# A change to a kernel

A Trainium2 kernel in raw Bass. Each change is traced through the code before it is run; then its result is given, and at the end why.

## The inputs

From the reference program:

~~~python
D_MODEL = 1024
BATCH = 1
SEQ = 256
DEPTH = 2
N_MIXERS = 2
N_EVEN = (DEPTH + 1) // 2
N_ODD = DEPTH // 2
N_MOD = 6
POOL_WINDOWS = (2, 4, 8, 16)
N_POOL_GROUPS = len(POOL_WINDOWS)
POOL_GROUP_DIM = D_MODEL // N_POOL_GROUPS
N_HEADS = 8
HEAD_DIM = D_MODEL // (2 * N_HEADS)
V_HEAD_DIM = 2 * HEAD_DIM
LAMBDA_VEC_INIT_STD = 0.1
N_BUCKETS = 32
MAX_DISTANCE = 128
Q_BLOCK = 128
D_FF = ((8 * D_MODEL // 3 + 255) // 256) * 256
N_EXPERTS = 8
TOP_K = 2
D_FF_EXPERT = 7 * D_MODEL // 2
EPS = 1e-6
kernel_name = "hybrid_pool_diffattn_moe_trunk"
_drawn_inputs = setup_inputs
def setup_inputs(seed: int = 0) -> dict:
    key = jax.random.key(seed)
    ks = jax.random.split(key, 17)
    f32 = jnp.float32
    D = D_MODEL
    nrm = lambda k, shape, fan_in: jax.random.normal(k, shape, f32) * (fan_in ** -0.5)
    return {
        "x": jax.random.normal(ks[0], (BATCH, SEQ, D), f32),
        "c": jax.random.normal(ks[1], (BATCH, D), f32),
        "w_mod": nrm(ks[2], (DEPTH, D, N_MOD * D), D) * 0.5,
        "b_mod": 0.01 * jax.random.normal(ks[3], (DEPTH, N_MOD * D), f32),
        "norm_g": 1.0 + 0.05 * jax.random.normal(ks[4], (DEPTH, 4, D), f32),
        "pool_w": nrm(ks[5], (N_EVEN, N_POOL_GROUPS, POOL_GROUP_DIM, POOL_GROUP_DIM), POOL_GROUP_DIM),
        "pool_scale": 1.0 + 0.1 * jax.random.normal(ks[6], (N_EVEN, D), f32),
        "w_qkv": nrm(ks[7], (N_ODD, D, 3 * D), D),
        "w_o": nrm(ks[8], (N_ODD, D, D), D),
        "subln_g": 1.0 + 0.05 * jax.random.normal(ks[9], (N_ODD, V_HEAD_DIM), f32),
        "lambda_vecs": LAMBDA_VEC_INIT_STD * jax.random.normal(ks[10], (N_ODD, 4, HEAD_DIM), f32),
        "rel_bias": 0.5 * jax.random.normal(ks[11], (N_BUCKETS, N_HEADS), f32),
        "ffn_w_gu": nrm(ks[12], (N_EVEN, D, 2 * D_FF), D),
        "ffn_w_down": nrm(ks[13], (N_EVEN, D_FF, D), D_FF),
        "w_router": nrm(ks[14], (N_ODD, D, N_EXPERTS), D),
        "moe_w_gu": nrm(ks[15], (N_ODD, N_EXPERTS, D, 2 * D_FF_EXPERT), D),
        "moe_w_down": nrm(ks[16], (N_ODD, N_EXPERTS, D_FF_EXPERT, D), D_FF_EXPERT),
    }
def setup_inputs(seed=0):
    import zlib
    import numpy as np
    out = dict(_drawn_inputs(seed))
    spreads = {}
    factors = {}
    for name, (base, spread) in spreads.items():
        noise = np.random.default_rng([zlib.crc32(name.encode()), seed]).standard_normal(out[name].shape)
        drawn = base * np.exp(spread * noise) if base else spread * noise
        out[name] = __import__('jax').numpy.asarray(drawn.astype(out[name].dtype))
    for name, factor in factors.items():
        out[name] = (out[name] * factor).astype(out[name].dtype)
    return out
~~~

## The kernel

This version passes the check below. Parts that the changes do not touch are left out, as marked.

~~~python
import math
from contextlib import ExitStack
import numpy as np
import concourse.bass as bass
from concourse import mybir
from concourse.alu_op_type import AluOpType as ALU
ACT = mybir.ActivationFunctionType
AX_X = mybir.AxisListType.X
F32 = mybir.dt.float32
F32R = mybir.dt.float32r
BF16 = mybir.dt.bfloat16
I32 = mybir.dt.int32
U32 = mybir.dt.uint32
P = 128
D = 1024
S = 256
T = S // P
# ... lines 18 to 20 left out
WINDOWS = (2, 4, 8, 16)
NH = 8
HD = 64
N_BUCKETS = 32
MAX_DISTANCE = 128
FF = 2816
NE = 8
FE = 3584
LAMBDA_INIT = 0.8 - 0.6 * math.exp(-0.3 * 1)
NEG = -3.0e38
RAW = 6
SPL = 3
UNIT = 2048
FC = 256
NCF = FF // FC
FCE = 1792
NCE = FE // FCE
# ... lines 38 to 45 stand in the diff
    return sum(g != 2 for g, _ in HEAD[:r + 1])
FFN_MODS = [[], [(1, 0, 0), (1, 0, 1)], [(1, 0, 2), (1, 0, 3)], [(1, 1, 0), (1, 1, 1)], [(1, 1, 2), (1, 1, 3)],
            [(0, 5, 0), (0, 5, 1)], [(0, 5, 2), (0, 5, 3)], [(1, 2, 0), (1, 2, 1)], [(1, 2, 2), (1, 2, 3), (1, 3, 0)],
            [(1, 3, 1), (1, 3, 2), (1, 3, 3)]]
QKV_MODS = [[], [(1, 4, 0), (1, 4, 1)], [(1, 4, 2), (1, 4, 3)], [(1, 5, 0), (1, 5, 1)], [(1, 5, 2), (1, 5, 3)], []]
QKV_ORDER = (4, 0, 1, 2, 3, 5)
R_FFN, Q_FFN = len(HEAD), 0
def raw_loads(r):
    return 32 * (r // RAW + 1 - (r >= RAW + WIDE))
def finished(r):
    return r - R_FFN + 1
HT_PARTS = KC
EDGE = max(WINDOWS)
MIX_ORDER = (1, 0)
BAND = P + EDGE
def ffn_steps():
    r, q, n, steps = R_FFN + 2, 2, 0, []
# ... lines 63 to 66 left out
FFN_STEPS, R_LAST_DOWN, Q_LAST_DOWN, N_QKV_MODS = ffn_steps()
# ... lines 68 to 81 left out
ROW = [[0, 1, 2, 3, 4, 5], [6, 0, 1, 2, 3, 4]]
# ... lines 83 to 93 left out
def done_rank(l, g):
    return sum((b % 3 == 0) == (g % 3 == 0)
               for a in range(l + 1) for b in ROW_ORDER[a] if row_rank(a, b) <= row_rank(l, g))
def shape_constants():
# ... lines 98 to 100 left out
    consts[:, 2] = np.triu(np.ones((P, P)), 1)
# ... lines 102 to 127 left out
def build_trunk(nc, x, c, w_mod, b_mod, norm_g, pool_w, pool_scale, w_qkv, w_o, subln_g, lambda_vecs,
# ... lines 129 to 135 left out
    with ExitStack() as ctx:
        def sb(name, shape, dt=F32):
            return ctx.enter_context(nc.sbuf_tensor(name, shape, dt))
        def sem(name):
            return ctx.enter_context(nc.semaphore(name))
# ... lines 141 to 143 left out
        raw = sb("raw", [P, RAW, UNIT])
# ... lines 145 to 159 left out
        tmp = sb("tmp", [P, 2304])
# ... lines 161 to 185 left out
        ident, ones, before, slots = (consts[:, i, :] for i in range(4))
# ... lines 187 to 193 left out
        sg = tmp[:, 0:512]
        actf = tmp[:, 512:1024]
        act_3 = act_in[:, :].rearrange("p (g j) -> p g j", g=GROUPS)
        sel = tmp[:, 1024:1280].rearrange("p (t s) -> p t s", t=T)
        rt = tmp[:, 1792:2304]
        wr_wide = tmp[:, 1280:1536].rearrange("p (k e) -> p k e", k=KC)
        parts = [tmp[:, 1536:1664], tmp[:, 1664:1792], tmp[:, 512:640]]
# ... lines 201 to 212 left out
        rows = early("rows", [P, 7, D])
        scr = early("scr", [P, 6 * D])
        ysb = early("ysb", [P, T, D])
        gain = early("gain", [P, 2, D])
# ... lines 217 to 227 left out
        o_lo = [whx0[:, :]] + [wlo[:, (Q_WO + i) % SPL, :] for i in range(SPL)]
        halves = rows[:, :, :].rearrange("p r d -> p (r d)")
        ring = [raw[:, (R_MOE + i) % RAW, :] for i in range(RAW)] + [halves[:, 5 * D:7 * D]]
        for i in range(SPL):
            ring += [ring_w[:, h * SPL + (Q_WO + i) % SPL, :] for h in range(2)]
        ring += [halves[:, 0:2 * D], halves[:, 2 * D:4 * D], scr[:, 0:2 * D]]
        ring = [slot[:, 0:UNIT_E] for slot in ring]
        pool_m = scr[:, 0:4 * P].rearrange("p (g s) -> p g s", g=4)
        pool_band = act_in[:, 0:4 * (BAND + EDGE)].rearrange("p (g s) -> p g s", g=4)
        poolw = scr[:, 1536:3584].rearrange("p (g c e) -> p g c e", g=4, c=2)
        onehot = scr[0:N_BUCKETS, 3584:3840]
        relb = scr[0:N_BUCKETS, 3840:3848]
        bias_row = scr[0:NH, 3848:3848 + S + P]
        lamv = scr[:, 4352:4608].rearrange("p (v d) -> p v d", v=4)
        lamj = scr[:, 4608:4672]
        mcol = scr[0:9 * KC, 4672:4672 + P]
# ... lines 244 to 250 stand in the diff
        moe_out = scr[:, 2048:4096].rearrange("p (t d) -> p t d", t=T)
        y_rows = scr[:, 4096:4096 + 256 * GROUPS]
        chosen = scr[:, 4864:5376]
        chosen_t = chosen.rearrange("p (s i t) -> p i t s", i=2, t=T)
        choice = scr[:, 5376:6144].rearrange("p (g s) -> p g s", g=GROUPS)
        hg = hs[:, 0, 0:256 * GROUPS]
        pooled_t = ysb[:, :, :].rearrange("p t (k s) -> p (t k) s", s=S)
        bias_t = ysb[:, :, :].rearrange("p t (k s) -> p (t k) s", s=S)
        att_s = [tmp[:, 768 * b:768 * b + 768].rearrange("p (c k) -> p c k", c=2) for b in range(3)]
        att_at = [gain[:, 0, 384 * b:384 * b + 384] for b in range(2)]
        junk = gain[:, 0, 768:1024].rearrange("p (t e) -> p t e", t=T)
        ps = ctx.enter_context(nc.psum_tensor("ps", [P, 8, 512], F32))
        def bank(b, n=512):
            return ps[:, b, 0:n]
        VALUE_BANK = (5, 5, 5, 5, 5, 6, 7, 5)
        def head_row(g):
            i = HEAD_ORDER.index(g)
            return rows[:, 3, 256 * i:256 * i + 256]
        def head_slot(r):
            i = r - RAW
            if 0 <= i < WIDE:
                return ring_w[:, i, :], slot_loaded[i], 32
            return raw[:, r % RAW, :], raw_loaded[r % RAW], raw_loads(r)
# ... lines 274 to 289 left out
        def turned_bank(b):
            return bank(2 + b % 2)
        raw_loaded = [sem(f"raw_loaded{i}") for i in range(RAW)]
        head_done = sem("head_done")
        gate_done = sem("gate_done")
        slot_loaded = [sem(f"slot_loaded{i}") for i in range(RING - RAW)]
        hi_ready = sem("hi_ready")
        unit_done = sem("unit_done")
        unit_used = sem("unit_used")
        x_loaded = sem("x_loaded")
        c_loaded = sem("c_loaded")
        consts_loaded = sem("consts_loaded")
        more_consts_loaded = sem("more_consts_loaded")
        pool_loaded = [sem(f"pool_loaded{i}") for i in range(2)]
        small_loaded = sem("small_loaded")
        lam_loaded = sem("lam_loaded")
# ... lines 306 to 315 stand in the diff
        first_hi = sem("first_hi")
        first_lo = sem("first_lo")
        mcol_loaded = sem("mcol_loaded")
        cols_ps = sem("cols_ps")
        cols_ready = sem("cols_ready")
        col_ps = sem("col_ps")
# ... lines 322 to 327 stand in the diff
        zeros_ready = sem("zeros_ready")
        silu_ready = sem("silu_ready")
        gemv = sem("gemv")
        row_ps = sem("row_ps")
        row_done = sem("row_done")
        shift_done = sem("shift_done")
        gated = sem("gated")
        scaled = sem("scaled")
        scale_folded = sem("scale_folded")
        ss_ready = sem("ss_ready")
        half_ready = sem("half_ready")
        half_ps = sem("half_ps")
        y_half = sem("y_half")
        tile_half = sem("tile_half")
        shift_turned_ps = sem("shift_turned_ps")
        shift_turned = sem("shift_turned")
# ... lines 344 to 353 left out
        x_done = sem("x_done")
# ... lines 355 to 415 left out
        e_act = sem("e_act")
        e_turned = sem("e_turned")
        y_ps = sem("y_ps")
        y_left = sem("y_left")
        y_right = sem("y_right")
        out_ready = sem("out_ready")
        stored_half = sem("stored_half")
        scat_ps = sem("scat_ps")
        scat_done = sem("scat_done")
        sum_done = sem("sum_done")
        stored = sem("stored")
        ring_loaded = [raw_loaded[(R_MOE + i) % RAW] for i in range(RAW)] + slot_loaded
        def loads_at(m):
            i = m % RING
            return 16 * (m // RING + 1) + (raw_loads(R_MOE + i) - 32 if i < RAW else 32 * (i < RAW + WIDE))
        block = ctx.enter_context(nc.Block())
# ... lines 432 to 439 stand in the diff
                    if HEAD[u][0] == 2:
                        sp.wait_ge(gate_done, u + 1 - summed(u))
                    else:
                        sp.wait_ge(head_done, summed(u))
                if r >= R_FFN + RAW:
                    sp.wait_ge(unit_done, finished(r - RAW))
                dst, landed, _ = head_slot(r)
                for view, src in halves(dst):
                    sp.dma_start(view, src).then_inc(landed, 16)
            def mod_unit(l, g, pair):
                def halves(dst):
                    for kk in range(2):
                        yield (dst[:, kk * D:(kk + 1) * D],
                               w_mod[l].rearrange("(p k) f -> p k f", k=KC)[:, pair * 2 + kk, g * D:(g + 1) * D])
                return halves
            def gu_unit(w, width, chunk, kh):
# ... lines 456 to 475 left out
            for r, (g, pair) in enumerate(HEAD):
                load(r, 0, mod_unit(0, g, pair))
# ... lines 478 to 484 left out
            for s, r, _, mods, _ in FFN_STEPS:
# ... lines 486 to 498 left out
            def experts(ps_no):
                u0 = ps_no * NE * EXPERT_UNITS
                def unit(m, e, later, last, src):
                    i = m % RING
                    if ps_no == 0 and m < RING and not last:
                        if i < RAW:
                            sp.wait_ge(unit_done, finished(R_MOE + i - RAW))
                        elif i == RAW:
                            sp.wait_ge(unit_used, Q_WO + 1)
                        elif i < RAW + 1 + 2 * SPL:
                            sp.wait_ge(unit_used, Q_WO + 2 + (i - RAW - 1) // 2)
                        elif i == RAW + 1 + 2 * SPL:
                            sp.wait_ge(gated, 2 * T + 2)
                        elif i == RAW + 2 + 2 * SPL:
# ... lines 513 to 553 left out
            over = experts(0)
            with sp.If(over > 0):
                for ps_no in range(1, ROUNDS):
                    experts(ps_no)
            rows_out = out[0].rearrange("(t p) d -> p t d", p=P)
            sp.wait_ge(out_ready, 2)
            sp.dma_start(rows_out[:, 0, :], xs[:, 0, :]).then_inc(stored, 16)
            sp.wait_ge(out_ready, 3)
            sp.dma_start(rows_out[:, 1, 0:512], xs[:, 1, 0:512]).then_inc(stored, 16)
            sp.wait_ge(stored, 16 * 2)
            sp.wait_ge(stored_half, 16)
        @block.gpsimd
        def _(pool):
            pool.dma_start(mcol[0:6 * KC, :], b_mod[0, :].rearrange("(r j) -> r j", j=P)).then_inc(mcol_loaded, 16)
            for i in range(3):
                pool.dma_start(mcol[(6 + i) * KC:(7 + i) * KC, :],
                               norm_g[i // 2, 2 * (i % 2), :].rearrange("(r j) -> r j", j=P)).then_inc(mcol_loaded, 16)
# ... lines 571 to 578 stand in the diff
            pool.memset(bias_row[:, S:S + P], NEG).then_inc(dist_ready, 1)
            pool.memset(minus_half[:, :], -0.5).then_inc(half_ready, 1)
            pool.memset(rows[:, 5, :], 0.0).then_inc(rows_zeroed, 1)
            pool.wait_ge(rows_zeroed, 2)
            pool.dma_start(rows[0:1, 5, :], b_mod[0:1, 5 * D:6 * D]).then_inc(bmod_loaded[1], 16)
            def next_gain(i, before):
                pool.wait_ge(row_done, done_rank(*before))
                pool.dma_start(gain[:, i % 2, :], norm_g[i // 4, i % 4, :].partition_broadcast(P)).then_inc(gain_loaded[i % 2], 16)
            def inverse_roots(i, col):
                for t in range(T):
                    cc = 4 * i + col + t
                    pool.wait_ge(ss_ready, cc + 1)
                    if cc in IN_HALVES:
                        pool.tensor_scalar(ss[:, cc:cc + 1], ss[:, cc:cc + 1], ss_half[:, cc - Y1[0]:cc - Y1[0] + 1], EPS,
                                           ALU.add, ALU.add).then_inc(ms_ready, 1)
                    else:
                        pool.tensor_scalar(ss[:, cc:cc + 1], ss[:, cc:cc + 1], EPS, None, ALU.add).then_inc(ms_ready, 1)
# ... lines 596 to 599 left out
            pool.wait_ge(wide_ready, 1)
            pool.wait_ge(pool_loaded[1], 16)
            for ch in range(2):
                pool.tensor_tensor(poolw[:, :, ch, :], poolw[:, :, ch, :], rows[:, 6, :].rearrange("p (g e) -> p g e", g=4),
# ... lines 604 to 606 left out
            pool.memset(rows[:, 0:3, :], 0.0).then_inc(rows_zeroed, 1)
            pool.memset(rows[:, 6, :], 0.0).then_inc(rows_zeroed, 1)
            pool.wait_ge(rows_zeroed, 4)
            pool.dma_start(rows[0:1, 0:3, :], b_mod[1:2, D:4 * D].rearrange("a (g d) -> a g d", d=D)).then_inc(bmod_loaded[2], 16)
            pool.dma_start(rows[0:1, 6, :], b_mod[1:2, 0:D]).then_inc(bmod_loaded[2], 16)
            pool.wait_ge(col_ps, 4)
            pool.memset(rows[:, 3:5, :], 0.0).then_inc(rows_zeroed, 1)
            pool.wait_ge(rows_zeroed, 5)
            pool.dma_start(rows[0:1, 3:5, :], b_mod[1:2, 4 * D:6 * D].rearrange("a (g d) -> a g d", d=D)).then_inc(bmod_loaded[3], 16)
# ... lines 616 to 636 left out
            for pair in range(4):
                pool.wait_ge(omse_ready, pair + 1)
                o4 = oss[:, 2 * pair:2 * pair + 2, :].rearrange("p h t -> p (h t)")
                pool.tensor_tensor(o4, o4, minus_half[:, 0:4], ALU.pow).then_inc(orstd_ready, 1)
            pool.wait_ge(o_ps, NH)
            pool.dma_start(gain[:, 0, :], norm_g[1, 2, :].partition_broadcast(P)).then_inc(gain_loaded[0], 16)
# ... lines 643 to 714 left out
        def _(act):
            def high(r, q, rounds=0, qo=0):
                act.wait_ge(raw_loaded[r % RAW], raw_loads(r) + 32 * rounds)
                if q >= SPL - 1:
                    act.wait_ge(unit_used, max(q - SPL + 1, 1) + qo)
                act.activation(whi[:, q % SPL, :], raw[:, r % RAW, :], ACT.Copy).then_inc(hi_ready, 1)
            def square_x(i, t):
                if i == 0:
                    act.wait_ge(x_loaded, 16)
                else:
                    act.wait_ge(x_done, T * (i - 1) + t + 1)
# ... lines 726 to 737 left out
                act.copy(head_row(g), ps[:, HEAD_BANK[g], 0:256]).then_inc(head_copied, 1)
            def finish_shift(l, g):
                act.wait_ge(row_ps, row_rank(l, g))
                b = ROW_BANK[l][g]
                act.copy(rows[:, ROW[l][g], :].rearrange("p (h d) -> p h d", h=2), ps[:, b:b + 2, :]).then_inc(shift_done, 1)
            act.wait_ge(c_loaded, 16)
            act.activation(silu_c[:, :], silu_c[:, :], ACT.Silu).then_inc(silu_ready, 1)
            def copy_wide(i, b, dst):
                act.wait_ge(wide_ps, i + 1)
                act.copy(dst.rearrange("p (h d) -> p h d", h=2), ps[:, b:b + 2, :]).then_inc(wide_ready, 1)
            for t in range(T):
                square_x(0, t)
            act.wait_ge(cols_ps, 1)
            act.copy(cols[:, :, :], ps[:, 6, 0:9 * KC].rearrange("p (i k) -> p i k", k=KC)).then_inc(cols_ready, 1)
            act.wait_ge(dist_ps, 1)
            act.activation(bias_row[:, 0:S], ps[0:NH, 5, 0:S], ACT.Copy, scale=HD ** 0.5).then_inc(dist_ready, 1)
            for t in range(T):
                normalize_tile(0, t)
            copy_wide(0, 2, rows[:, 6, :])
            copy_wide(1, 2, gain[:, 1, :])
            head_sum(1)
            act.wait_ge(col_ready, 1)
            for b in range(4):
                act.wait_ge(pooled_ps, b + 1)
                for k in (2 * b, 2 * b + 1):
                    act.activation(pooled_t[:, k, :], ps[:, 4 + b, (k % 2) * S:(k % 2) * S + S], ACT.Copy,
                                   scale=modc[:, 0, k:k + 1]).then_inc(pooled_ready, 1)
            square_mixed(1)
            head_sum(0)
            square_mixed(0)
            square_x(1, 0)
            square_x(1, 1)
            normalize_tile(1, 0)
            normalize_tile(1, 1)
            head_sum(4)
            act.wait_ge(gate_done, 4)
            act.wait_ge(head_done, summed(RAW + WIDE - 1))
            head_sum(3)
            def first_high(k):
                u, kk = divmod(k, 4)
                act.wait_ge(raw_loaded[(R_FFN + u) % RAW], raw_loads(R_FFN + u))
                part = slice(512 * kk, 512 * kk + 512)
                act.activation(whi[:, u, part], raw[:, (R_FFN + u) % RAW, part], ACT.Copy).then_inc(hi_ready if kk == 3 else first_hi, 1)
            def high_shifted(k):
                act.wait_ge(ht_v, k + 1)
                act.wait_ge(col_ready, 4)
# ... lines 784 to 793 left out
            for s, r, q, mods, _ in FFN_STEPS:
# ... lines 795 to 825 left out
            def square_residual(t):
# ... lines 827 to 829 left out
                act.wait_ge(x_done, T + t + 1)
# ... lines 831 to 864 left out
            def project_high(u):
                act.wait_ge(raw_loaded[(R_WO + u) % RAW], raw_loads(R_WO + u))
                if u:
                    act.wait_ge(unit_used, Q_WO - 3 + u)
                act.activation(o_hi[u], raw[:, (R_WO + u) % RAW, :], ACT.Copy).then_inc(hi_ready, 1)
# ... lines 870 to 881 left out
            def at_copy(h):
# ... lines 883 to 885 left out
                act.copy(att_at[h % 2], bank(4, 384)).then_inc(at_ready, 1)
# ... lines 887 to 925 left out
            def square_sum():
                act.wait_ge(x_done, T * 2 + 1)
# ... lines 928 to 936 left out
            def square_sum_halves():
# ... lines 938 to 940 left out
                act.wait_ge(x_done, T * 2 + 2)
# ... lines 942 to 949 left out
            def turned(t, b):
                act.wait_ge(ht_ps, 4 * 2 + 2 * t + b + 1)
                act.copy(ht32[:, 4 * b:4 * b + 4, t * P:t * P + P],
                         bank(2 * t + b).rearrange("p (k s) -> p k s", k=4)).then_inc(ht32_ready, 1)
# ... lines 954 to 958 left out
            act.wait_ge(row_done, done_rank(1, 4))
            turned_shift()
            parts_copied(0, bank(4, P))
# ... lines 962 to 965 left out
            parts_copied(2, bank(1, P))
# ... lines 967 to 970 left out
            def experts(ps_no):
                q0, j0, n0 = Q_MOE + ps_no * NE * EXPERT_UNITS, ps_no * NE, ps_no * NE * NCE
                b0 = ps_no * (NE - 1)
                def gathered_left():
                    act.wait_ge(g_ps, 1)
                    act.activation(g_t[:, 0:4, 0:CAP], by_slot(bank(3)), ACT.Copy).then_inc(g_hi, 1)
# ... lines 977 to 1030 left out
        def _(dve):
# ... lines 1032 to 1036 left out
            def low(r, q, rounds=0, qo=0):
                dve.wait_ge(hi_ready, q + 1 + qo)
                dve.tensor_tensor(wlo[:, q % SPL, :], raw[:, r % RAW, :], whi[:, q % SPL, :].bitcast(F32),
# ... lines 1040 to 1042 left out
            def gemv_unit(r, l, g, cols, n, rounds=0, ro=0, no=0):
                dve.wait_ge(raw_loaded[r % RAW], raw_loads(r) + 32 * rounds)
                row = rows[:, ROW[l][g], :]
                if n > 0:
                    dve.wait_ge(unit_done, finished(r - 1) + ro)
                dve.scalar_tensor_tensor(row, raw[:, r % RAW, 0:D], cols(0), row, ALU.mult, ALU.add).then_inc(gemv, 1)
                dve.wait_ge(gemv, n + 1 + no)
                dve.scalar_tensor_tensor(row, raw[:, r % RAW, D:2 * D], cols(1), row, ALU.mult, ALU.add).then_inc(unit_done, 1)
            def gemv_units(r, mods, n):
                for i, (l, g, pair) in enumerate(mods):
                    gemv_unit(r + i, l, g, lambda kk: silu_c[:, 2 * pair + kk:2 * pair + kk + 1], n + i)
            def gate_unit(pair):
                src, landed, n = head_slot(HEAD.index((2, pair)))
                row = rows[:, ROW[0][2], :]
                if pair == 0:
                    dve.wait_ge(bmod_loaded[0], 16)
                else:
                    dve.wait_ge(gate_done, pair)
                dve.wait_ge(landed, n)
                link(dve.scalar_tensor_tensor(row, src[:, 0:D], silu_c[:, 2 * pair:2 * pair + 1], row, ALU.mult, ALU.add))
                dve.scalar_tensor_tensor(row, src[:, D:2 * D], silu_c[:, 2 * pair + 1:2 * pair + 2], row,
                                         ALU.mult, ALU.add).then_inc(gate_done, 1)
            def finish_rows(l, groups):
                for g in groups:
# ... lines 1067 to 1069 left out
                    row = rows[:, ROW[l][g], :].rearrange("p (h d) -> p h d", h=2)
                    i = 4 * l + ROW_GAIN[g]
                    gv = gain[:, i % 2, :].rearrange("p (h d) -> p h d", h=2)
                    if i > 1:
                        dve.wait_ge(gain_loaded[i % 2], gain_loads(i))
                    else:
                        dve.wait_ge(wide_ready, 2)
                    if g % 3 == 1:
                        dve.scalar_tensor_tensor(row, src, 1.0, gv, ALU.add, ALU.mult).then_inc(row_done, 1)
                    else:
                        dve.tensor_tensor(row, src, gv, ALU.mult).then_inc(row_done, 1)
# ... lines 1081 to 1084 left out
            def residual_mixer():
                gv = rows[:, ROW[0][2], :].rearrange("p (h d) -> p h d", h=2)
                dve.wait_ge(row_done, done_rank(0, 2))
                for t in range(T):
                    dve.wait_ge(ss_ready, 3 + MIX_ORDER.index(t))
                    dve.tensor_tensor(rows[:, t, :].rearrange("p (h d) -> p h d", h=2), ps[:, 4 + 2 * t:6 + 2 * t, :], gv,
                                      ALU.mult).then_inc(gated, 1)
                    rs = inverse_root(0, 2 + MIX_ORDER.index(t))
                    dve.wait_ge(gated, t + 1)
                    dve.scalar_tensor_tensor(xs[:, t, :], rows[:, t, :], rs, xs[:, t, :], ALU.mult, ALU.add).then_inc(x_done, 1)
            def gated_tile(l, g, t, y_col):
                gv = rows[:, ROW[l][g], :].rearrange("p (h d) -> p h d", h=2)
                dve.wait_ge(ss_ready, y_col + 1)
                dve.tensor_tensor(ysb[:, t, :].rearrange("p (h d) -> p h d", h=2), ps[:, 4 + 2 * t:6 + 2 * t, :], gv,
                                  ALU.mult).then_inc(gated, 1)
            def residual_tile(t, base, y_col):
                dve.wait_ge(rstd_ready, y_col + 1)
                dve.wait_ge(gated, base + t + 1)
                dve.scalar_tensor_tensor(xs[:, t, :], ysb[:, t, :], rstd[:, y_col:y_col + 1], xs[:, t, :],
                                         ALU.mult, ALU.add).then_inc(x_done, 1)
            def scale_columns(i, n, src):
                dve.wait_ge(col_ps, n)
                dve.scalar_tensor_tensor(modc[:, 4, :], src, 1.0, cols[:, 3 * i + 1, :], ALU.add, ALU.add).then_inc(col_step, 1)
# ... lines 1108 to 1121 stand in the diff
            dve.wait_ge(m1_ps, 1)
            for k in range(KC):
                dve.wait_ge(pooled_ready, k + 1)
# ... lines 1125 to 1132 stand in the diff
            dve.wait_ge(col_ready, 3)
            for k in range(KC):
                dve.wait_ge(ht_ps, k // 2 + 1)
                dve.tensor_scalar(hv[:, k * S:k * S + S], ps[:, 4 + k // 2, (k % 2) * S:(k % 2) * S + S], modc[:, 2, k:k + 1], None,
                                  ALU.mult).then_inc(ht_v, 1)
            dve.wait_ge(col_ps, 4)
            dve.tensor_tensor(modc[:, 3, :], head_columns(3), cols[:, 3, :], ALU.add).then_inc(col_ready, 1)
            def first_low(k):
                u, kk = divmod(k, 4)
                if kk == 3:
                    dve.wait_ge(hi_ready, u + 1)
                else:
                    dve.wait_ge(first_hi, 3 * u + kk + 1)
                part = slice(512 * kk, 512 * kk + 512)
                dve.tensor_tensor(wlo[:, u, part], raw[:, (R_FFN + u) % RAW, part], whi[:, u, part].bitcast(F32),
                                  ALU.subtract).then_inc(unit_done if kk == 3 else first_lo, 1)
            def low_shifted(k):
# ... lines 1150 to 1197 left out
            def gated_halves(t):
                gv = rows[:, ROW[0][5], :]
# ... lines 1200 to 1202 left out
                dve.tensor_tensor(ysb[:, t, 512:D], ps[:, 5 + 2 * t, :], gv[:, 512:D], ALU.mult).then_inc(gated, 1)
            def residual_halves(t):
# ... lines 1205 to 1208 left out
                dve.wait_ge(gated, T + t + 1)
                dve.scalar_tensor_tensor(xs[:, t, 512:D], ysb[:, t, 512:D], rs, xs[:, t, 512:D], ALU.mult, ALU.add).then_inc(x_done, 1)
            def normalize_tile(t):
# ... lines 1212 to 1215 left out
                dve.wait_ge(x_done, T + t + 1)
                dve.tensor_scalar(hs[:, t, 512:D], xs[:, t, 512:D], rs, None, ALU.mult).then_inc(h_ready, 1)
            dve.wait_ge(row_done, done_rank(0, 5))
# ... lines 1219 to 1229 left out
            def low_half(h, sem_out):
                a, sl = slice(h * D, h * D + D), (Q_QKV + 1) % SPL
                dve.wait_ge(hi_ready, Q_QKV + 2)
                dve.tensor_tensor(wlo[:, sl, a], raw[:, (R_QKV + 1) % RAW, a], whi[:, sl, a].bitcast(F32), ALU.subtract).then_inc(sem_out, 1)
# ... lines 1234 to 1240 left out
            dve.wait_ge(x_done, T + 2)
# ... lines 1242 to 1248 left out
            def low_first_group(h):
                a, sl = slice(h * D, h * D + D), (Q_QKV + 2) % SPL
                dve.wait_ge(hi_ready, Q_QKV + 3)
                return dve.tensor_tensor(wlo[:, sl, a], raw[:, R_GROUP[1] % RAW, a], whi[:, sl, a].bitcast(F32), ALU.subtract)
# ... lines 1253 to 1264 left out
            def project_low(u):
                dve.wait_ge(hi_ready, Q_WO + u + 1)
                x, y = raw[:, (R_WO + u) % RAW, :], o_hi[u].bitcast(F32)
# ... lines 1268 to 1306 left out
            def head_eps(pair):
                dve.wait_ge(oms_ready, 2 * T * (pair + 1))
                o4 = oss[:, 2 * pair:2 * pair + 2, :].rearrange("p h t -> p (h t)")
                dve.tensor_scalar(o4, o4, EPS, None, ALU.add).then_inc(omse_ready, 1)
            def head_norm(pair):
                dve.wait_ge(orstd_ready, pair + 1)
                for h in (2 * pair, 2 * pair + 1):
# ... lines 1314 to 1355 left out
            dve.tensor_copy(counting[:, 1, :], ones).then_inc(counting_ready, 1)
            dve.wait_ge(wr_loaded, 32)
            dve.tensor_copy(gates[:, :, NE], numbers[:, 0:T])
            dve.wait_ge(row_done, done_rank(1, 4))
            dve.wait_ge(shift_done, done_rank(1, 3))
            def shifted_tile(t):
                dve.wait_ge(rstd_ready, X3[t] + 1)
                dve.wait_ge(scaled, t + 1)
                dve.scalar_tensor_tensor(hs[:, t, :], hs[:, t, :], rstd[:, X3[t]:X3[t] + 1], rows[:, ROW[1][3], :],
# ... lines 1365 to 1367 left out
            dve.wait_ge(x_done, 2 * T + 1)
            dve.tensor_tensor(hs[:, 0, :], xs[:, 0, :], rows[:, ROW[1][4], :], ALU.mult).then_inc(scaled, 1)
            shifted_tile(0)
            gv, sv, rs = rows[:, ROW[1][2], :], rows[:, ROW[1][4], :], rstd[:, Y2[1]:Y2[1] + 1]
# ... lines 1372 to 1375 left out
            dve.tensor_tensor(ysb[:, 1, right], ps[:, 7, :], gv[:, right], ALU.mult).then_inc(gated, 1)
# ... lines 1377 to 1379 left out
            dve.wait_ge(gated, 2 * T + 2)
            dve.scalar_tensor_tensor(xs[:, 1, right], ysb[:, 1, right], rs, xs[:, 1, right], ALU.mult, ALU.add).then_inc(x_done, 1)
            dve.wait_ge(tile_half, 3 * T + 2)
            dve.tensor_tensor(hs[:, 1, left], xs[:, 1, left], sv[:, left], ALU.mult).then_inc(tile_half, 1)
            dve.wait_ge(x_done, 2 * T + 2)
# ... lines 1385 to 1406 left out
            link(dve.scalar_tensor_tensor(posm[:, :, :], bank(5, 16).rearrange("p (t e) -> p t e", t=T), 1.0, mask, ALU.add, ALU.mult))
# ... lines 1408 to 1421 left out
            def experts(ps_no):
# ... lines 1423 to 1449 left out
                def gathered_right():
                    dve.wait_ge(g_ps, 2)
                    dve.tensor_copy(g_t[:, 4:8, 0:CAP], by_slot(bank(4))).then_inc(g_lo, 1)
# ... lines 1453 to 1497 left out
                else:
# ... lines 1499 to 1503 left out
                    dve.wait_ge(row_done, done_rank(1, 5))
# ... lines 1505 to 1543 left out
            gv = rows[:, ROW[1][5], :]
            dve.wait_ge(row_done, done_rank(1, 5))
            for t in range(T):
                for half in range(2):
                    y = scattered_ps(t, half)
                    dve.wait_ge((y_half, ss_ready)[half], (T + 2, 15)[half] + t)
                    dve.tensor_tensor(y, y, by_quarter(gv[:, half * 512:half * 512 + 512]), ALU.mult).then_inc(gated, 1)
                rs = inverse_root(3, 2 + t)
                for half in range(2):
                    dve.wait_ge(gated, T * 3 + 2 * t + half + 1)
# ... lines 1554 to 1556 left out
        def _(pe):
            def row_sum(l, g):
                for h in range(2):
                    mm = pe.matmul(bank(ROW_BANK[l][g] + h), ones, rows[:, ROW[l][g], h * 512:h * 512 + 512], start=True, stop=True)
# ... lines 1561 to 1578 left out
            def keep_clock(b, n):
                for i in range(n):
                    pe.matmul(bank(b, P), zeros[:, :], zeros[:, :], start=True, stop=True)
            def head_units(units):
                for r in units:
                    g, pair = HEAD[r]
                    src, landed, n = head_slot(r)
                    pe.wait_ge(landed, n)
                    for kk in range(2):
                        k = 2 * pair + kk
                        for j in range(4):
                            mm = pe.matmul(tile_out(j, HEAD_BANK[g], 0, 256), silu_c[:, k:k + 1].broadcast_to([P, 32]),
                                           src[:, kk * D + 256 * j:kk * D + 256 * j + 256],
                                           start=(k == 0), stop=(k == KC - 1), skip_group_check=True)
                    mm.then_inc(head_done, 1)
            def turn_columns(g):
                pe.wait_ge(head_copied, HEAD_ORDER.index(g) + 1)
                for i in range(2):
                    mm = pe.matmul(head_columns(g)[:, i:KC:2], head_row(g)[:, i * P:i * P + P], ident[:, 0:P:32],
                                   start=True, stop=True, skip_group_check=True)
# ... lines 1599 to 1605 stand in the diff
                    for k in (2 * b, 2 * b + 1):
                        c0 = (k % 2) * S
                        g = k // 2
                        if t == 0:
                            mm = pe.matmul(ps[:, 4 + b, c0:c0 + BAND], hs[:, 0, k * P:k * P + P], pool_band[:, g, 0:BAND],
                                           start=(k % 2 == 0), stop=False, skip_group_check=True)
                        else:
                            mm = pe.matmul(ps[:, 4 + b, c0 + P:c0 + S], hs[:, 1, k * P:k * P + P], pool_m[:, g, :],
                                           start=False, stop=True, skip_group_check=True)
                mm.then_inc(pooled_ps, 1)
            def mix(t):
                for g in range(4):
                    for k in range(2):
                        mm = pe.matmul(ps[:, 4 + 2 * t + g // 2, (g % 2) * FC:(g % 2) * FC + FC],
                                       pooled_t[:, 2 * g + k, t * P:t * P + P], poolw[:, g, k, :],
# ... lines 1621 to 1626 stand in the diff
            pe.wait_ge(mcol_loaded, 64)
# ... lines 1628 to 1636 stand in the diff
            pe.wait_ge(dist_ready, 2)
# ... lines 1638 to 1664 stand in the diff
                pe.wait_ge(h_ready, T + t + 1)
                for b in range(4):
                    for k in (2 * b, 2 * b + 1):
                        c0 = (k % 2) * S + t * P
                        mm = pe.transpose(ps[:, 4 + b, c0:c0 + P], hs[:, t, k * P:k * P + P], ident)
                    if t:
# ... lines 1671 to 1686 stand in the diff
            def ffn_gate_up(s, r, q, first=False):
                for kh in range(2):
                    if not first:
                        pe.wait_ge(unit_done, finished(r + kh))
                    sl = (q + kh) % SPL
                    for kk in range(4):
                        k = 4 * kh + kk
                        if first:
                            if kk < 3:
                                pe.wait_ge(first_lo, 3 * kh + kk + 1)
                            else:
                                pe.wait_ge(unit_done, finished(r + kh))
                            pe.wait_ge(ht_lo, k + 1)
                        for jj in range(2):
                            for g in range(2):
                                c0 = kk * 512 + g * FC + jj * P
                                o = ps[:, 2 * (s % 2) + jj, g * S:g * S + S]
# ... lines 1704 to 1706 left out
            def ffn_down(s, r, q):
# ... lines 1708 to 1710 left out
                for jj in range(2):
                    for t in range(T):
                        a = slice(jj * S + t * P, jj * S + t * P + P)
                        for half in range(2):
                            w = slice(jj * D + half * 512, jj * D + half * 512 + 512)
                            mm = three(bank(4 + 2 * t + half), ahi[:, a], alo[:, a], whi[:, sl, w], wlo[:, sl, w], False, False, True)
                mm.then_inc(unit_used, 1)
            ffn_gate_up(0, R_FFN, 0, first=True)
            pe.wait_ge(x_done, T)
            for b in range(4, 8):
                zero_bank(b)
            for s, r, q, mods, _ in FFN_STEPS[:-1]:
                ffn_gate_up(s + 1, r, q)
                ffn_down(s, r + 2 + len(mods), q + 2)
            _, r, q, mods, _ = FFN_STEPS[-1]
# ... lines 1726 to 1728 left out
            def down_tile(t, hi_part, lo_part, sl, last):
                for half in range(2):
                    for jj in range(2):
                        a = slice(jj * S + t * P, jj * S + t * P + P)
                        w = slice(jj * D + half * 512, jj * D + half * 512 + 512)
                        mm = three(bank(4 + 2 * t + half), hi_part[:, a], lo_part[:, a], whi[:, sl, w], wlo[:, sl, w],
# ... lines 1735 to 1743 left out
            def half_sums(h):
                for i, g in enumerate((1, 0)):
                    for k in range(4):
                        mm = pe.matmul(ps[:, 3 - h, 4 * i + k:4 * i + k + 1], rows[:, ROW[1][g], (4 * h + k) * P:(4 * h + k) * P + P],
                                       ones[:, 0:1], start=True, stop=True)
                mm.then_inc(col_ps, 1)
            down_tile(1, ahi, alo, (q + 2) % SPL, False).then_inc(unit_used, 1)
            pe.wait_ge(row_done, done_rank(0, 5))
# ... lines 1752 to 1781 left out
            for t in range(T):
                for kh in range(2):
# ... lines 1784 to 1788 left out
                    for kk in range(4):
# ... lines 1790 to 1795 left out
                        mm = three(bank(t), thi3[:, k, t * P:t * P + P], tlo3[:, k, t * P:t * P + P],
# ... lines 1797 to 1802 left out
            def last_values(k):
# ... lines 1804 to 1807 left out
                for t in range(T):
                    mm = three(bank(6 + t), thi3[:, k, t * P:t * P + P], tlo3[:, k, t * P:t * P + P],
# ... lines 1810 to 1868 left out
            for t in range(T):
                if t:
                    pe.wait_ge(row_done, done_rank(1, 4))
                for u in range(4):
# ... lines 1873 to 1879 left out
                    for kk in range(4):
# ... lines 1881 to 1887 left out
                        mm = three(bank(4 + 2 * t + half), thi3[:, k, t * P:t * P + P], tlo3[:, k, t * P:t * P + P],
# ... lines 1889 to 1903 left out
            def turn_shift():
                for k in range(KC):
                    mm = pe.transpose(ps[:, 2, 32 * k:32 * k + 32], rows[0:32, ROW[1][3], k * P:k * P + P], ident[0:32, 0:32])
# ... lines 1907 to 1921 left out
            router(bank(4, P), ht32[:, :, 0:P], 1)
# ... lines 1923 to 1926 left out
            keep_clock(0, 12)
            turn_tokens(1)
            router(bank(1, P), ht32[:, :, P:S], 3)
            fold_parts(1, 3, bank(5, NE)).then_inc(lg_ps, 1)
            pe.wait_ge(gated, 2 * T + 2)
            row_sum(1, 5)
            keep_clock(0, 8)
# ... lines 1934 to 1941 left out
            keep_clock(0, 8)
            def experts(ps_no):
# ... lines 1944 to 2055 left out
                if ps_no == 0:
                    pe.wait_ge(row_done, done_rank(1, 5))
# ... lines 2058 to 2078 left out
def kernel(x, c, w_mod, b_mod, norm_g, pool_w, pool_scale, w_qkv, w_o, subln_g, lambda_vecs, rel_bias,
# ... lines 2080 to 2083 left out
    arrays = dict(x=x, c=c, w_mod=w_mod, b_mod=b_mod, norm_g=norm_g, pool_w=pool_w, pool_scale=pool_scale,
# ... lines 2085 to 2095 left out
~~~

## The check

Each version is built for the chip and then run in the instruction-level simulator with its race detector on. The run must end, and the outputs must be finite and agree with the reference within bounds. A version can fail by a data race, a semaphore race, a deadlock, NaN or inf, wrong values, a read of memory that it has not written, or a refusal by the build. The simulator fills memory that was never written with NaN and refuses most reads of bytes that still belong to an earlier tile. The race detector takes semaphore waits and drains, with what follows from them, as order. Queue order serves between TensorE's matmuls and transposes, except in the row-tile case below; on another engine it does not order a compute instruction's write after an earlier compute instruction's read, whatever the distance. It also counts as data races, when nothing orders them, two engines on one PSUM bank and 32-partition quadrant, reads included; two matmuls from different row tiles of one tiling mode into one bank and quadrant; and two Pool instructions in which different Q7 cores both read or both write the same 16 partitions, the cores being counted from each operand's start partition. A wait on an engine's compute instruction covers its earlier compute instructions. Most reads of SBUF or PSUM bytes last written under another tensor's name are refused, padding included.

## Change 1, to the kernel above

~~~diff
--- before.py
+++ after.py
@@ -38,8 +38,7 @@
 UNIT_E = FCE
 RING = 16
 HEAD_ORDER = (1, 0, 4, 3)
-HEAD = [(1, 0), (1, 1), (1, 2), (1, 3), (0, 0), (0, 1), (2, 0), (0, 2), (2, 1), (0, 3), (2, 2), (2, 3),
-        (4, 0), (4, 1), (4, 2), (4, 3), (3, 0), (3, 1), (3, 2), (3, 3)]
+HEAD = [(g, pair) for g in (1, 0, 2, 4, 3) for pair in range(4)]
 HEAD_BANK = {1: 1, 0: 0, 4: 0, 3: 1}
 WIDE = 6
 def summed(r):
@@ -244,7 +243,7 @@
         shift_c = gain[:, 0, 0:KC]
         hv = tmp[:, 0:UNIT]
         hv3 = hv.rearrange("p (k s) -> p k s", k=KC)
-        wide_src = tmp[0:1, 0:2 * D]
+        wide_rows = [rows[:, 6, :], gain[:, 1, :]]
         qk_t = scr[:, 0:4096].rearrange("p (m s) -> p m s", m=2 * NH)
         vs = scr[:, 4096:6144].rearrange("p (t e) -> p t e", t=T)
         ht32 = scr[:, 0:2048].rearrange("p (k s) -> p k s", k=KC)
@@ -306,10 +305,9 @@
         pool_placed = sem("pool_placed")
         subln_loaded = sem("subln_loaded")
         wr_loaded = sem("wr_loaded")
-        scale_loaded = sem("scale_loaded")
+        wide_loaded = sem("wide_loaded")
         gain_loaded = [sem(f"gain_loaded{i}") for i in range(2)]
         bmod_loaded = [sem(f"bmod_loaded{i}") for i in range(4)]
-        first_gain_loaded = sem("first_gain_loaded")
         wide_ps = sem("wide_ps")
         wide_ready = sem("wide_ready")
         head_copied = sem("head_copied")
@@ -322,6 +320,7 @@
         col_step = sem("col_step")
         col_ready = sem("col_ready")
         m1_ps = sem("m1_ps")
+        padded = sem("padded")
         pooled_done = sem("pooled_done")
         ht_v = sem("ht_v")
         rows_zeroed = sem("rows_zeroed")
@@ -432,8 +431,8 @@
         @block.sync
         def _(sp):
             def load(r, rounds, halves):
-                if 2 <= r < RAW + WIDE:
-                    _, landed, n = head_slot(r - 2)
+                if 3 <= r < RAW + WIDE:
+                    _, landed, n = head_slot(r - 3)
                     sp.wait_ge(landed, n)
                 if RAW + WIDE <= r < R_FFN + RAW:
                     u = r - RAW - WIDE if r < 2 * RAW + WIDE else r - RAW
@@ -571,8 +570,9 @@
             pool.dma_start(consts[:, 0:2, :], consts_in[:, 0:2 * P].rearrange("p (i s) -> p i s", i=2)).then_inc(consts_loaded, 16)
             pool.dma_start(relb, rel_bias).then_inc(small_loaded, 16)
             pool.dma_start(onehot, onehot_in).then_inc(small_loaded, 16)
-            pool.dma_start(wide_src[:, 0:D], pool_scale[0:1, :]).then_inc(scale_loaded, 16)
-            pool.dma_start(wide_src[:, D:2 * D], norm_g[0, 1:2, :]).then_inc(first_gain_loaded, 16)
+            pool.wait_ge(padded, 2)
+            pool.dma_start(wide_rows[0][0:1], pool_scale[0:1, :]).then_inc(wide_loaded, 16)
+            pool.dma_start(wide_rows[1][0:1], norm_g[0, 1:2, :]).then_inc(wide_loaded, 16)
             pool.memset(rows[:, 2, :], 0.0).then_inc(rows_zeroed, 1)
             pool.wait_ge(rows_zeroed, 1)
             pool.dma_start(rows[0:1, 2, :], b_mod[0:1, 2 * D:3 * D]).then_inc(bmod_loaded[0], 16)
@@ -1108,14 +1108,14 @@
                 dve.wait_ge(col_step, i + 1)
                 return dve.tensor_tensor(modc[:, 2 * i, :], modc[:, 4, :], cols[:, 6 + i, :], ALU.mult)
             dve.memset(zeros[:, :], 0.0).then_inc(zeros_ready, 1)
+            for row in wide_rows:
+                dve.memset(row, 0.0).then_inc(padded, 1)
             dve.wait_ge(pool_loaded[0], 16)
             dve.tensor_copy(pool_m[:, :, 0:EDGE], pool_band[:, :, BAND:BAND + EDGE]).then_inc(pool_placed, 1)
             dve.tensor_copy(pool_m[:, :, EDGE:P], pool_band[:, :, EDGE:P]).then_inc(pool_placed, 1)
             dve.wait_ge(cols_ready, 1)
             scale_columns(0, 1, head_columns(1)).then_inc(col_ready, 1)
             dve.wait_ge(silu_ready, 1)
-            gate_unit(0)
-            gate_unit(1)
             dve.wait_ge(col_ps, 2)
             dve.tensor_tensor(modc[:, 1, :], head_columns(0), cols[:, 0, :], ALU.add).then_inc(col_ready, 1)
             dve.wait_ge(col_ready, 2)
@@ -1125,8 +1125,8 @@
                 g = k // 2
                 dve.scalar_tensor_tensor(pooled_t[:, k, 0:EDGE], ps[:, 1, g * EDGE:g * EDGE + EDGE], modc[:, 1, k:k + 1],
                                          pooled_t[:, k, 0:EDGE], ALU.mult, ALU.add).then_inc(pooled_done, 1)
-            gate_unit(2)
-            gate_unit(3)
+            for pair in range(4):
+                gate_unit(pair)
             finish_rows(0, (2,))
             residual_mixer()
             scale_columns(1, 3, head_columns(4)).then_inc(col_ready, 1)
@@ -1599,7 +1599,7 @@
                 mm.then_inc(col_ps, 1)
             def spread(i, b):
                 for h in range(2):
-                    mm = pe.matmul(bank(b + h), ones[0:1, :], wide_src[:, i * D + h * 512:i * D + h * 512 + 512], start=True, stop=True)
+                    mm = pe.matmul(bank(b + h), ones, wide_rows[i][:, h * 512:h * 512 + 512], start=True, stop=True)
                 mm.then_inc(wide_ps, 1)
             def pooled(b):
                 for t in range(T):
@@ -1621,6 +1621,7 @@
                                        start=(g % 2 == 0 and k == 0), stop=(k == 1), skip_group_check=True)
                 mm.then_inc(mix_ps, 1)
             pe.wait_ge(zeros_ready, 1)
+            keep_clock(4, 85)
             pe.wait_ge(silu_ready, 1)
             head_units((0,))
             pe.wait_ge(consts_loaded, 16)
@@ -1628,9 +1629,8 @@
             pe.transpose(ps[:, 6, 0:9 * KC], mcol, ident[0:9 * KC, 0:9 * KC]).then_inc(cols_ps, 1)
             pe.wait_ge(small_loaded, 32)
             pe.matmul(ps[0:NH, 5, 0:S], relb, onehot, start=True, stop=True).then_inc(dist_ps, 1)
-            pe.wait_ge(scale_loaded, 16)
-            spread(0, 2)
             head_units((1,))
+            keep_clock(4, 8)
             pe.wait_ge(pool_placed, 2)
             pe.wait_ge(h_ready, T)
             pe.wait_ge(cols_ready, 1)
@@ -1638,27 +1638,30 @@
             for b in range(4):
                 pooled(b)
             head_units((2,))
-            pe.wait_ge(wide_ready, 1)
-            pe.wait_ge(first_gain_loaded, 16)
-            spread(1, 2)
+            pe.wait_ge(wide_loaded, 32)
+            spread(0, 2)
             head_units((3,))
             turn_columns(1)
-            pe.wait_ge(wide_ready, 2)
+            pe.wait_ge(wide_ready, 1)
+            spread(1, 2)
             pe.wait_ge(col_ready, 1)
             for g in range(4):
                 mm = pe.matmul(ps[:, 1, g * EDGE:g * EDGE + EDGE], ones, pool_band[:, g, 0:EDGE], start=(g == 0), stop=True,
                                skip_group_check=True)
             mm.then_inc(m1_ps, 1)
-            head_units((4,))
+            head_units((4, 5))
             pe.wait_ge(pooled_ready, KC)
             pe.wait_ge(scale_folded, 2)
             mix(MIX_ORDER[0])
-            head_units((5,))
-            head_units((7,))
-            head_units((9,))
+            head_units((6, 7))
             turn_columns(0)
+            pe.wait_ge(wide_ready, 2)
+            keep_clock(3, 20)
             pe.wait_ge(pooled_done, KC)
             mix(MIX_ORDER[1])
+            for pair in range(1, 4):
+                pe.wait_ge(gate_done, pair)
+                keep_clock(3, 20)
             pe.wait_ge(gate_done, 4)
             row_sum(0, 2)
             def turn(t):
@@ -1671,16 +1674,25 @@
                         mm.then_inc(ht_ps, 1)
             pe.wait_ge(col_ready, 2)
             head_units((12,))
+            pe.wait_ge(row_done, done_rank(0, 2))
+            keep_clock(3, 12)
+            pe.wait_ge(gated, 1)
             head_units((13,))
+            pe.wait_ge(x_done, 1)
+            keep_clock(3, 12)
+            pe.wait_ge(gated, T)
             head_units((14,))
-            pe.wait_ge(gated, T)
+            keep_clock(3, 16)
+            turn(0)
             head_units((15,))
             turn_columns(4)
-            turn(0)
+            turn(1)
             head_units((16,))
-            turn(1)
+            keep_clock(3, 20)
             head_units((17,))
+            keep_clock(3, 20)
             head_units((18,))
+            keep_clock(3, 20)
             head_units((19,))
             turn_columns(3)
             keep_clock(3, 24)
~~~

### Trace

1. Hunks in order.
 - HEAD becomes `(1,*), (0,*), (2,*), (4,*), (3,*)`, still 20 units; raw and wide slots, `summed`, `head_slot` affected.
 - `wide_src` (one partition of `tmp`) becomes `wide_rows = [rows[:, 6, :], gain[:, 1, :]]`.
 - Semaphores: `scale_loaded` and `first_gain_loaded` go, `wide_loaded` and `padded` come.
 - SP throttle: `head_slot(r - 2)` becomes `head_slot(r - 3)`.
 - Pool: waits `padded` 2, then two one-row DMAs on `wide_loaded`.
 - DVE: two memsets on `padded`; all four `gate_unit` calls now follow the pooled corrections.
 - PE `spread`: K=128 operands `ones` and `wide_rows[i]`, banks 2 and 3.
 - PE: `keep_clock(4, 85)`; `spread(0, 2)` removed from its early place, `keep_clock(4, 8)` added.
 - PE: `spread(0, 2)` before `head_units((3,))`; `spread(1, 2)` after `turn_columns(1)`; head units renumbered; `keep_clock(3, ...)`.
 - PE: more bank 3 clock matmuls, extra waits on `row_done`, `gated` and `x_done`, turns moved.

2. HEAD order against the counts. Units 0..3 are group 1, 4..7 group 0, 8..11 group 2, 12..15 group 4, 16..19 group 3. PE runs 0, 1, 2, 3, (4, 5), (6, 7), 12, ..., 19, exactly the non-2 units in ascending order. So `head_done` reaches `summed(r)` when unit r is done: unit 0 gives 1, unit 7 gives 8, unit 12 gives 9. Load r=12 has u=0 and waits `head_done` 1 before reusing raw slot 0. Load r=17 has u=5 and waits 6. Load r=18 has u=12 and waits `summed(12)` = 9, and slot 0's previous tenant is r=12. Load r=25 has u=19 and waits 16. No u in use is a group 2 unit: u takes 0..5 and 12..19. The slot reuse closes on those waits.

3. The wide slots hold units 6..11: group 0 pairs 2 and 3, and the gates. Is anything overwritten before being read? ACT waits `gate_done` 4 and `head_done` `summed(11)` = 8 before the first `whi` writes, which covers all six. `gate_unit(pair)` finds its slot by `HEAD.index((2, pair))` = 8..11, so it follows the new order. This closes.

4. The throttle: r=3 waits for unit 0 at 32, r=9 for unit 6 (`slot_loaded[0]`, 32), r=11 for unit 8. Each value is the full count of that slot's two DMAs. It only permits three loads in flight on separate semaphores; the Trainium skill's DMA page asks for one semaphore per in-flight slot, which holds here.

5. Padding of `wide_rows`. DVE memsets both rows with no wait in front except the `zeros` memset, each adding 1 to `padded`. Pool waits 2, so the DMAs follow both memsets. Each DMA adds 16 to `wide_loaded`, and PE waits 32, the sum of both, so a partial fill by one cannot pass. `wide_rows[0][0:1]` is [1, 1024], matching `pool_scale[0:1, :]`; `norm_g[0, 1:2, :]` also is [1, 1024]. Partitions 1..127 are zeros, so `ones` times the row broadcasts row 0. `ones` is covered by PE's earlier wait `consts_loaded` 16. Values are right.

6. Is the in-place write-back safe? `copy_wide(0, 2, rows[:, 6, :])` waits `wide_ps` 1, which comes after the matmuls that read `rows[:, 6, :]`; `copy_wide(1, ...)` writes `gain[:, 1, :]` after `wide_ps` 2. The reads precede the writes. What the omitted lines of `square_x` write is not printed, so no verdict is drawn there.

7. Order between PE and ACT around the wide copies. PE now issues:
`spread(0, 2)`, `head_units((3,))`, `turn_columns(1)`, `pe.wait_ge(wide_ready, 1)`, `spread(1, 2)`.
`spread` increments `wide_ps` once per call, on the last of its two matmuls. After `spread(0, 2)`, `wide_ps` is 1.
`turn_columns(1)` opens with `pe.wait_ge(head_copied, HEAD_ORDER.index(g) + 1)`; the index of 1 in (1, 0, 4, 3) is 0, so PE needs `head_copied` >= 1.

8. Who increments `head_copied`? The printed increment is on ACT: `act.copy(head_row(g), ps[:, HEAD_BANK[g], 0:256]).then_inc(head_copied, 1)`, the tail of the helper called as `head_sum(g)`. ACT's program, untouched by any hunk, reads: `normalize_tile(0, t)` for both tiles, then `copy_wide(0, 2, rows[:, 6, :])`, `copy_wide(1, 2, gain[:, 1, :])`, `head_sum(1)`. Before the first `head_sum` no other call of it appears.
Does ACT reach `head_sum(1)`? `copy_wide(0, ...)` waits `wide_ps` 1: met; it raises `wide_ready` to 1. `copy_wide(1, ...)` runs `act.wait_ge(wide_ps, i + 1)` with i = 1, so it needs 2. The second increment belongs to `spread(1, 2)`, which PE has placed after `turn_columns(1)`.
PE waits for `head_copied` 1 from ACT, while ACT waits for `wide_ps` 2 from PE. Neither has another source. Before the change, `spread(1, 2)` stood ahead of `head_units((3,))` and `turn_columns(1)`, so `wide_ps` reached 2 first. The moved call closes a cycle.

9. Can ACT pass its wait another way? Waits on one engine's stream hold what follows; the Trainium skill's PSUM page calls ScalarE's queue strict FIFO, so `head_sum(1)` does not overtake `copy_wide(1, ...)`. PE's pull-ahead concerns weight loads, per the TensorE page, and not the matmuls of `spread(1, 2)`. The cycle holds on every schedule.

10. Do PE and ACT get that far? PE before this needs `zeros_ready`, `silu_ready`, units 0..3, the constants and small loads, `pool_placed` 2, `h_ready` 2, `cols_ready`, `dist_ready` 2 and `wide_loaded` 32. ACT supplies `cols_ready`, a `dist_ready` count and the normalised tiles before `copy_wide(0, ...)`. Pool's `padded` wait and DVE's early memsets need nothing from PE. So both engines arrive at the pair, or stop earlier; either way the run does not end.

11. PSUM before the stop. `keep_clock(4, 85)` and `keep_clock(4, 8)` write bank 4 columns 0..127 before `pooled(0)` starts that bank; the printed early readers are on banks 6 (columns) and 5 (bias), and both are engines other than PE on other banks. `spread(0, 2)` uses banks 2 and 3, which nothing printed has read earlier. No collision closes before the hang.

12. The later parts, briefly. `keep_clock(3, 20)` comes after `wide_ready` 2, so ACT would have finished banks 2 and 3. `row_sum(0, 2)` follows `gate_done` 4. The turns write banks 4 to 7: `turn(0)` and `turn(1)` follow `gated` 2, after which DVE has read both tiles' mixer banks; ACT's squares of those banks come through `ss_ready`, which DVE waits for before gating. None of this is reached.

13. Weighing. The load order, the slot counts and the padded rows close on their waits. The certain fault is the circular wait: PE at `turn_columns(1)` for `head_copied` 1, ACT at `copy_wide(1, ...)` for `wide_ps` 2. It is met early and on every schedule. DVE then stays short of `col_ready` 1's inputs, and SP stops on `head_done`. A deadlock is the forecast.

Verdict before the run: it deadlocks (chance of passing: 3 in 100).

### Result

The version deadlocked.

~~~text
DeadlockException: Deadlock detected!
simulate(): machine quiescent with 54 timeline(s) still parked — deadlock:
  core 0 I-102: parked on SemWait { wait: SyncWait { sync_type: semaphore, id: 106, ant_name: Some("head_done"), wait_mode: sem_ge_imm, wait_value: Some(5), wait_reg: None }, receive_overhead_ns: 0 }
  core 0 I-2152: parked on SemWait { wait: SyncWait { sync_type: semaphore, id: 164, ant_name: Some("ss_ready"), wait_mode: sem_ge_imm, wait_value: Some(3), wait_reg: None }, receive_overhead_ns: 35 }
  core 0 I-2846: parked on SemWait { wait: SyncWait { sync_type: semaphore, id: 139, ant_name: Some("wide_ps"), wait_mode: sem_ge_imm, wait_value: Some(2), wait_reg: None }, receive_overhead_ns: 8 }
[cut]
~~~

## Trying a fix

Steps 7 to 9 already found this fault. I-2846, parked on `wide_ps` 2, matches ACT's `copy_wide(1, ...)`, and I-102, parked on `head_done` 5, matches SP's load waiting for unit 4. `spread(1, 2)` must precede `turn_columns(1)`, as ACT copies it before `head_sum(1)`. The message is cut before any `head_copied` line.

~~~diff
--- before.py
+++ after.py
@@ -1642,7 +1642,7 @@
             spread(0, 2)
             head_units((3,))
-            turn_columns(1)
             pe.wait_ge(wide_ready, 1)
             spread(1, 2)
+            turn_columns(1)
             pe.wait_ge(col_ready, 1)
             for g in range(4):
~~~

`wide_ready` 1 needs only `spread(0, 2)`, so PE can issue `spread(1, 2)`, ACT's second copy gets `wide_ps` 2, and `head_sum(1)` can follow. The relative order of that spread, its copy and the column turn is again the order of the passing version. What remains at risk is hidden so far: scratch in left-out lines over the padded rows, and bank 3 under the new clock matmuls. The printed waits cover the known readers, so a pass is likelier than not. Chance of passing: 77 in 100.

The patched version passed the check.

The run confirms that the cycle is gone and that the rest of change 1 passes with it; no hunk was tested alone, and the patched version was not run on a chip. The patch cures the fault, but gives up the column turn's place ahead of the wait for `wide_ready` 1 and the second spread. "must precede" is too strong: it holds for ACT's printed order, and by the printed waits moving `copy_wide(1, ...)` behind `head_sum(1)` would also break the cycle, though part of `head_sum` is left out.

## Why change 1 failed

The rule, from the code: each engine takes its waits in stream order, and when two engines each wait for an increment that lies only behind the other's wait, neither wait ends. Before change 1, `spread(1, 2)` stood before `head_units((3,))` and `turn_columns(1)`, so both spreads were issued before PE waited for ACT's head copy. A chip would hang too (not run): the Trainium skill's PSUM page calls ScalarE's queue strict FIFO.

The trace in hindsight. Steps 7 to 9 decided it, and they hold. The slot counts of step 2 recheck: `summed(4)` is 5, `summed(12)` 9 and `summed(19)` 16. Step 8 took the `head_copied` increment to belong to `head_sum`, whose `def` line is left out; the passing run agrees with that reading but does not print the line. Step 12's claim that ACT's squares reach DVE through `ss_ready` rests on left-out lines, and the failing run did not get that far. The patched version settles for the checker that the remaining hunks hold together.

To carry over. When an instruction that makes an increment is moved behind a wait, follow the streams on which that wait depends: what the wait needs must not lie, directly or through other engines, behind a wait for the moved increment.
